# A change to a kernel

A Trainium2 kernel in Tile. Each change is traced through the code before it is run; then its result is given, and at the end why.

## The inputs

From the reference program:

~~~python
D_MODEL = 2048
BATCH = 1
SEQ = 512
DEPTH = 2
N_MIXERS = 2
N_RET_LAYERS = (DEPTH + 1) // 2
N_MLA_LAYERS = DEPTH // 2
EPS = 1e-6
ROPE_BASE = 10000.0
BLOCK = 128
RET_HEADS = 8
RET_DK = D_MODEL // RET_HEADS
RET_DV = 2 * RET_DK
RET_WIDTH = RET_HEADS * RET_DV
RET_QK = RET_HEADS * RET_DK
RET_IN = 2 * RET_QK + 2 * RET_WIDTH
MLA_HEADS = 16
MLA_NOPE = 128
MLA_ROPE = 64
MLA_V = 128
MLA_Q_RANK = 512
MLA_KV_RANK = 512
MLA_WIDTH = MLA_HEADS * MLA_V
MLA_IN = MLA_Q_RANK + MLA_KV_RANK + MLA_ROPE + MLA_WIDTH
kernel_name = "hybrid_retention_mla_adaln"
_drawn_inputs = setup_inputs
def setup_inputs(seed: int = 0) -> dict:
    key = jax.random.key(seed)
    ks = jax.random.split(key, 18)
    def w(k, shape, fan_in, gain=1.0):
        return jax.random.normal(k, shape, jnp.float32) * (gain * fan_in ** -0.5)
    def gain(k, shape):
        return 1.0 + 0.05 * jax.random.normal(k, shape, jnp.float32)
    x = jax.random.normal(ks[0], (BATCH, SEQ, D_MODEL), jnp.float32)
    c = jax.random.normal(ks[1], (BATCH, D_MODEL), jnp.float32)
    start = jax.random.randint(ks[2], (BATCH, 1), 0, 1024, dtype=jnp.int32)
    positions = start + jnp.arange(SEQ, dtype=jnp.int32)[None, :]
    return {
        "x": x,
        "c": c,
        "positions": positions,
        "ada_w": w(ks[3], (DEPTH, D_MODEL, 3 * D_MODEL), D_MODEL, 0.5),
        "ada_b": 0.01 * jax.random.normal(ks[4], (DEPTH, 3 * D_MODEL), jnp.float32),
        "norm_g": gain(ks[5], (DEPTH, D_MODEL)),
        "ret_w_in": w(ks[6], (N_RET_LAYERS, D_MODEL, RET_IN), D_MODEL),
        "ret_gn_g": gain(ks[7], (N_RET_LAYERS, RET_WIDTH)),
        "ret_w_out": w(ks[8], (N_RET_LAYERS, RET_WIDTH, D_MODEL), RET_WIDTH),
        "mla_w_in": w(ks[9], (N_MLA_LAYERS, D_MODEL, MLA_IN), D_MODEL),
        "mla_q_norm_g": gain(ks[10], (N_MLA_LAYERS, MLA_Q_RANK)),
        "mla_w_uq": w(ks[11], (N_MLA_LAYERS, MLA_Q_RANK, MLA_HEADS * (MLA_NOPE + MLA_ROPE)), MLA_Q_RANK),
        "mla_kv_norm_g": gain(ks[12], (N_MLA_LAYERS, MLA_KV_RANK)),
        "mla_w_ukv": w(ks[13], (N_MLA_LAYERS, MLA_KV_RANK, MLA_HEADS * (MLA_NOPE + MLA_V)), MLA_KV_RANK),
        "mla_w_out": w(ks[14], (N_MLA_LAYERS, MLA_WIDTH, D_MODEL), MLA_WIDTH),
        "final_norm_g": gain(ks[15], (D_MODEL,)),
    }
def setup_inputs(seed=0):
    import zlib
    import numpy as np
    out = dict(_drawn_inputs(seed))
    spreads = {}
    factors = {'ada_b': 5.757,
     'norm_g': 2.897,
     'ret_gn_g': 5.685,
     'mla_q_norm_g': 8.0,
     'mla_kv_norm_g': 8.0}
    for name, (base, spread) in spreads.items():
        noise = np.random.default_rng([zlib.crc32(name.encode()), seed]).standard_normal(out[name].shape)
        drawn = base * np.exp(spread * noise) if base else spread * noise
        out[name] = jnp.asarray(drawn.astype(out[name].dtype))
    for name, factor in factors.items():
        out[name] = (out[name] * factor).astype(out[name].dtype)
    return out
~~~

## The kernel

This version passes the check below. Parts that the changes do not touch are left out, as marked.

~~~python
import math
from contextlib import ExitStack, contextmanager
import concourse.bass as bass
import concourse.tile as tile
from concourse import mybir
from concourse.masks import make_causal_mask, make_identity
from concourse._compat import with_exitstack
F32 = mybir.dt.float32
F32R = mybir.dt.float32r
I32 = mybir.dt.int32
AF = mybir.ActivationFunctionType
ALU = mybir.AluOpType
AX = mybir.AxisListType
P = 128
T = 512
NT = T // P
D = 2048
KD = D // P
EPS = 1e-6
RH = 8
# ... lines 21 to 25 left out
def shape_constants():
# ... lines 27 to 32 left out
    gamma = 1.0 - np.exp2(-5.0 - np.arange(RH, dtype=np.float64))
# ... lines 34 to 58 left out
    out,
):
    nc = tc.nc
    PE, ACT, DVE, POOL = nc.tensor, nc.scalar, nc.vector, nc.gpsimd
    x, out = x[0], out[0]
    w_ret_in, w_ret_out = ret_w_in[0], ret_w_out[0]
    w_mla_in, w_uq, w_ukv, w_mla_out = mla_w_in[0], mla_w_uq[0], mla_w_ukv[0], mla_w_out[0]
    base = ctx.enter_context(tc.tile_pool(name="base", bufs=1))
    psum = ctx.enter_context(tc.tile_pool(name="psum", bufs=4, space=bass.MemoryType.PSUM))
    dram = ctx.enter_context(tc.tile_pool(name="dram", bufs=1, space=bass.MemoryType.DRAM))
# ... lines 69 to 75 stand in the diff
    gate_d = dram.tile([2, D], F32, name="gate_d")
    def big(name, dt=F32R):
        return base.tile([P, 2, T], dt, tag="big", bufs=16, name=name)
    def k4(name, dt=F32R):
        return base.tile([P, 2, T], dt, tag="k4", bufs=8, name=name)
    def k4b(name, dt=F32R):
        return base.tile([P, 2, T], dt, tag="k4b", bufs=4, name=name)
    def tmp(name, shape=(P, T)):
        return base.tile(list(shape), F32, tag="tmp", bufs=6, name=name)
    def acc(name):
        return psum.tile([P, T], F32, tag="acc", bufs=4, name=name)
    def aux(name):
        return psum.tile([P, T], F32, tag="aux", bufs=4, name=name)
    def small(name, n=1):
        return base.tile([P, n], F32, tag="small", bufs=24, name=name)
# ... lines 91 to 99 left out
    def rsqrt(src, n, mul, name):
        v = small(f"{name}_v", n)
        DVE.tensor_scalar(out=v, in0=src, scalar1=mul, scalar2=EPS, op0=ALU.mult, op1=ALU.add)
        r = small(f"{name}_r", n)
        POOL.tensor_tensor(out=r, in0=v, in1=mhalf[:, :n], op=ALU.pow)
        return r
    def split(src, hi, lo):
        ACT.copy(hi, src)
        DVE.tensor_sub(lo, src, hi.bitcast(F32))
    def load_w(parts, a, b, name, later=None, where=None):
        raw = base.tile([P, a, b], F32, tag="raw", bufs=3, name=f"{name}_raw")
        for dst, src in parts:
            nc.sync.dma_start(dst(raw), src)
        where = where or (("whi", 3), ("wlo", 3))
        hi, lo = (
            base.tile([P, a, b], F32R, tag=tag, bufs=n, name=f"{name}_{p}") for p, (tag, n) in zip(("hi", "lo"), where)
        )
        if later is None:
            split(raw, hi, lo)
        else:
            later.append(lambda: split(raw, hi, lo))
        return hi, lo
    def rows(w, u, n, c0, cn):
        return w[u * n * P : (u + 1) * n * P, c0 : c0 + cn].rearrange("(k p) n -> p k n", p=P)
    def whole(raw):
        return raw
# ... lines 126 to 129 left out
    def chunk(units, banks, lhs, rhs, evac, tail=1, order=None, seeded=False):
        nu, nb = len(units), len(banks)
# ... lines 132 to 134 left out
        for ui, (load, kts) in enumerate(units[: nu - tail]):
            w = load()
            steps = [(ki, b) for ki in range(len(kts)) for b in order]
            if ui == 0:
                steps = [(ki, b) for b in order for ki in range(len(kts))]
            for ki, b in steps:
                emit(w, kts, ki, b, ui == 0 and ki == 0, False)
            yield
        ws = [(load(), kts) for load, kts in units[nu - tail :]]
# ... lines 144 to 149 left out
    def run(gen, n=None, each=None):
        i = 0
        while n is None or i < n:
            if each is not None:
                each(i)
            if next(gen, StopIteration) is StopIteration:
# ... lines 156 to 169 left out
    vrows = tmp("vrows", (P, 2, P))
    DVE.memset(vrows[:, 1, :], 0.0)
    for r0, n, which, src in (
# ... lines 173 to 179 left out
    ):
        POOL.dma_start(vrows[r0 : r0 + n, which, :], src.rearrange("(r p) -> r p", p=P))
# ... lines 182 to 188 left out
    def modulate(i, ps_shift, ps_scale, k0, n):
        if ps_shift is not None:
            DVE.tensor_add(b_col[i][:, k0 : k0 + n], ps_shift, bias_c[i][:, k0 : k0 + n])
        if ps_scale is not None:
            s = small(f"mod{i}_{k0}", n)
            DVE.tensor_add(s, ps_scale, bias_c[i][:, KD + k0 : KD + k0 + n])
            return DVE.scalar_tensor_tensor(
                out=a_col[i][:, k0 : k0 + n], in0=s, scalar=1.0,
                in1=norm_c[i][:, k0 : k0 + n], op0=ALU.add, op1=ALU.mult,
            )
    def columns(ps, name):
        mc = small(name, 4)
        junk = tmp(f"{name}_d")
        for b in range(4):
            DVE.scalar_tensor_tensor(
                out=junk[:, b * P : (b + 1) * P], in0=ps[:, b * P : (b + 1) * P], scalar=1.0, in1=ident,
                op0=ALU.mult, op1=ALU.mult, accum_out=mc[:, b : b + 1],
            )
        return mc
    def make_h(i, kt, src, dst):
        sc, bi = a_col[i][:, kt : kt + 1], b_col[i][:, kt : kt + 1]
        ACT.activation(dst[:, 0, :], src, AF.Identity, bias=bi, scale=sc)
        hf = tmp(f"h{i}_{kt}f")
        ACT.activation(hf, src, AF.Identity, bias=bi, scale=sc)
# ... lines 213 to 215 left out
    def rotary_tables(cos, sin, col, signed, name, queue):
        pos_i = base.tile([P, T], I32, tag="tmp", bufs=6, name=f"{name}_pi")
# ... lines 218 to 220 left out
        DVE.tensor_scalar(out=r, in0=r, scalar1=rt[:, col : col + 1], scalar2=None, op0=ALU.mult)
        magic = 1.5 * 2.0**23
        DVE.tensor_scalar(out=k, in0=r, scalar1=1.0 / (2 * math.pi), scalar2=magic, op0=ALU.mult, op1=ALU.add)
        DVE.tensor_scalar(out=k, in0=k, scalar1=-magic, scalar2=None, op0=ALU.add)
        yield
        DVE.tensor_scalar(out=kh, in0=k, scalar1=magic * 2048, scalar2=None, op0=ALU.add)
        DVE.tensor_scalar(out=kh, in0=kh, scalar1=-magic * 2048, scalar2=None, op0=ALU.add)
        DVE.tensor_sub(k, k, kh)
        yield
        rest, step = 2 * math.pi, 2.0**-9
        for _ in range(4):
            part = math.floor(rest / step) * step
            rest -= part
            step *= 2.0**-12
            for q in (kh, k):
                DVE.scalar_tensor_tensor(out=r, in0=q, scalar=-part, in1=r, op0=ALU.mult, op1=ALU.add)
            yield
        lim = 3.1415925
        DVE.tensor_scalar(out=r, in0=r, scalar1=lim, scalar2=-lim, op0=ALU.min, op1=ALU.max)
        DVE.scalar_tensor_tensor(out=k, in0=r, scalar=-1.0, in1=r, op0=ALU.mult, op1=ALU.max)
        yield
        ACT.activation(sin, r, AF.Sin)
        ACT.activation(cos, k, AF.Sin, bias=rt[:, 3:4], scale=-1.0)
        if signed:
            DVE.tensor_scalar(out=sin, in0=sin, scalar1=rt[:, 2:3], scalar2=None, op0=ALU.mult)
# ... lines 246 to 258 left out
    def qk_parts(h, u):
        return [
            (lambda raw: raw[:, :, 0:256], rows(w_ret_in, u, 2, h * 256, 256)),
            (lambda raw: raw[:, :, 256:512], rows(w_ret_in, u, 2, 2048 + h * 256, 256)),
# ... lines 263 to 274 left out
    def first_load(kind, u):
        cn = 384 if kind == "g" else 512
        tags = (("k4b", 4), ("k4b", 4)) if kind == "g" else (("whi", 3), ("wlo", 3))
        raw = base.tile([P, 2, cn], F32, tag="raw", bufs=3, name=f"{kind}0_{u}_raw")
        c0 = {"v": 4096, "g": 8192}.get(kind)
        for dst, src in qk_parts(0, u) if kind == "qk" else [(whole, rows(w_ret_in, u, 2, c0, cn))]:
            nc.sync.dma_start(dst(raw), src)
        def prepare():
            hl = [base.tile([P, 2, cn], F32R, tag=t, bufs=n, name=f"{kind}0_{u}_{t}{i}") for i, (t, n) in enumerate(tags)]
            split(raw, *hl)
            loaded[kind, u] = hl
        return prepare
# ... lines 287 to 292 left out
    def add_row(am, aw, k, first):
        ck = cact[:, k : k + 1]
        if first:
            ACT.activation(am, aw[:, k % 2], AF.Identity, scale=ck)
        else:
            DVE.scalar_tensor_tensor(out=am, in0=aw[:, k % 2], scalar=ck, in1=am, op0=ALU.mult, op1=ALU.add)
    def sum_columns(u, am, rest=()):
        ps = aux(f"mc_{u}")
# ... lines 301 to 309 left out
    def swap(old, new):
        if old is not None:
            partial[old] = []
            for b, ps in enumerate(banks[old]):
                keep = l0p.tile([P, T], F32, tag="part", bufs=5, name=f"part_{old}_{len(loaded)}_{b}")
                ACT.copy(keep, ps)
                partial[old].append(keep)
        banks[new] = [acc(f"{new}0_{len(loaded)}_{b}") for b in range(4)]
        for b, keep in enumerate(partial.pop(new, ())):
            ACT.copy(banks[new][b], keep)
# ... lines 320 to 333 left out
    def behind(*engines):
        with ExitStack() as stack:
            for e in engines:
                ins = next((i for i in reversed(nc.cur_bb.bb.instructions) if i.engine == e), None)
                if ins is not None:
# ... lines 339 to 343 left out
    xs = [[big(f"x_{t}_{j}", F32) for j in range(2)] for t in range(NT)]
# ... lines 345 to 350 left out
    for i in range(NU):
        first_aw.append(queued(load_shift_scale, 0, i))
# ... lines 353 to 355 left out
    def square(t):
        ACT.activation(k4b(f"x_sq_{t}_0", F32), xs[t][0], AF.Square, accum_out=ss[t][:, 0:1])
        DVE.scalar_tensor_tensor(
            out=k4b(f"x_sq_{t}_1", F32), in0=xs[t][1], scalar=1.0, in1=xs[t][1], op0=ALU.mult, op1=ALU.mult,
# ... lines 360 to 364 left out
    def normalise(t):
        ACT.activation(xs[t][0], xs[t][0], AF.Identity, scale=norm[t])
        DVE.tensor_scalar(out=xs[t][1], in0=xs[t][1], scalar1=norm[t], scalar2=None, op0=ALU.mult)
    tables_d = dram.tile([2 * P, T], F32, name="tables_d")
# ... lines 369 to 382 left out
    def transpose(kt):
        ps = aux(f"xT_ps_{kt}")
# ... lines 385 to 390 left out
        return lambda: ACT.copy(xT[kt // 2][:, kt % 2, :], ps)
# ... lines 392 to 402 left out
    def make_first(u, mc):
# ... lines 404 to 411 left out
        for kt in (2 * u, 2 * u + 1):
            hT[kt] = big(f"hT_{kt}")
# ... lines 414 to 418 left out
    for u in range(NU):
# ... lines 420 to 459 left out
        else:
            for b, ps in enumerate(banks["v"]):
                st = tmp(f"v0_st{b}")
                queued(ACT.copy, st, ps)
                POOL.dma_start(v_d[b * P : (b + 1) * P, :], st)
# ... lines 465 to 467 left out
            for n, t in enumerate(ret_tables):
                POOL.dma_start(tables_d[n * P : (n + 1) * P, :], t)
# ... lines 470 to 477 left out
    def keep_rows(ps, dst_d, r0, name, func=AF.Identity, own=None):
        st = lpp.tile([P, T], F32, tag="st", bufs=2, name=name) if own is None else own(name)
        ACT.activation(st, ps, func)
        POOL.dma_start(dst_d[r0 : r0 + P, :], st)
# ... lines 482 to 490 left out
    def form_sums(u):
        e, o = (tmp(f"h_{2 * u + i}_f") for i in range(2))
# ... lines 493 to 499 left out
        for i in range(2):
            s = sums_tile(2 * u + i)
            split(f[:, 2 * i : 2 * i + 2, :], s[:, :, 0, :], s[:, :, 1, :])
            sums[2 * u + i] = s
    def form(n, u, b):
# ... lines 505 to 511 left out
    class Step:
        def __init__(self, load=None, prepare=None, multiply=None, follow=None, rows=0, sums=None, banks_free=False):
            self.units = [(load, prepare)] if load else []
            self.multiply, self.follow = multiply, follow or (lambda: None)
            self.rows, self.sums, self.banks_free = rows, sums, banks_free
            self.beside = {"load": [], "form": [], "multiply": []}
    def plain_steps(nu, kn, parts, cn, name, take, n, lhs, rhs, evac, **kw):
        banks = {}
        def step(u):
            w = {}
            def load():
                w["raw"] = base.tile([P, kn, cn], F32, tag="raw", bufs=3, name=f"{name}_{u}_r")
                for dst, src in parts(u):
                    nc.sync.dma_start(dst(w["raw"]), src)
            def prepare():
                w["hl"] = [
                    base.tile([P, kn, cn], F32R, tag=tag, bufs=3, name=f"{name}_{u}_{tag[1]}") for tag in ("whi", "wlo")
                ]
                split(w["raw"], *w["hl"])
            def multiply():
# ... lines 532 to 537 left out
                for ki, b in order:
                    last = u == nu - 1 and ki == kn - 1
                    mm3(banks[b], lhs(w["hl"], ki, u * kn + ki, b), rhs(w["hl"], ki, u * kn + ki, b), u + ki == 0, last)
# ... lines 541 to 544 left out
            return Step(load, prepare, multiply, follow, **{k: v(u) for k, v in kw.items()})
        return [step(u) for u in range(nu)]
# ... lines 547 to 549 left out
    def raw_tile(shape, name):
        turn[0] += 1
        if turn[0] % 2:
            return base.tile(shape, F32, tag="raw", bufs=3, name=f"{name}_r")
# ... lines 554 to 558 left out
    def seven_steps(h):
        x_, s_, y_, z_, m1, m4, m5 = ([None] * 2 for _ in range(7))
        def block(kt, j):
            return wvg[kt * P : (kt + 1) * P, j, h * T : (h + 1) * T]
        def product(banks, n, u, w, first):
            for b in range(2):
                a = form(n, u, b)
# ... lines 566 to 568 left out
        def put_by(ps, name):
            m = tmp(name)
            ACT.copy(m, ps)
            return m
        def step(second, u):
            n = f"vg{h}_{int(second)}{u}"
            w = {}
            def load():
                e_shape = [P, T] if second else [P, 2, T]
                if second:
                    w["o"], w["e"] = raw_tile([P, 2, T], f"{n}o"), raw_tile(e_shape, f"{n}e")
                    nc.sync.dma_start(w["o"], block(2 * u + 1, slice(0, 2)))
                    nc.sync.dma_start(w["e"], block(2 * u, 1))
                else:
                    w["e"], w["o"] = raw_tile(e_shape, f"{n}e"), raw_tile([P, 2, T], f"{n}o")
                    nc.sync.dma_start(w["e"], block(2 * u, slice(0, 2)))
                    nc.sync.dma_start(w["o"], block(2 * u + 1, slice(0, 2)))
            def prepare():
                e, o = w["e"], w["o"]
                if not second:
                    eh, el = part_tiles([P, 2, T], f"{n}e")
                    DVE.tensor_sub(e[:, 1, :], e[:, 1, :], e[:, 0, :])
                    ACT.copy(eh, e)
                    DVE.tensor_sub(o[:, 1, :], o[:, 1, :], e[:, 1, :])
                    DVE.tensor_sub(o[:, 0, :], o[:, 0, :], o[:, 1, :])
                    DVE.tensor_sub(el, e, eh.bitcast(F32))
                    oh, ol = part_tiles([P, 2, T], f"{n}o")
                    ACT.copy(oh, o)
                    DVE.tensor_sub(ol, o, oh.bitcast(F32))
                    w["b11"], w["t1"] = halves((eh, el), 2)
                    w["t4"], w["t2"] = halves((oh, ol), 2)
                else:
                    oh, ol = part_tiles([P, 2, T], f"{n}o")
                    ACT.copy(oh, o)
                    DVE.tensor_sub(e, o[:, 1, :], e)
                    DVE.tensor_sub(ol, o, oh.bitcast(F32))
                    eh, el = part_tiles([P, T], f"{n}e")
                    ACT.copy(eh, e)
                    DVE.tensor_sub(el, e, eh.bitcast(F32))
                    w["b21"], w["b22"] = halves((oh, ol), 2)
                    w["t3"] = (eh, el)
            def multiply():
# ... lines 611 to 623 left out
            def follow():
# ... lines 625 to 633 left out
                if second and u == KD // 2 - 1:
                    for b in range(2):
                        keep_rows(x_[b], v_d, h * T + b * P, f"v{h}_st{b}")
                    for b in range(2):
                        keep_rows(s_[b], g_d, h * T + b * P, f"g{h}_st{b}", AF.Silu, tmp)
                    for b in range(2):
                        r0 = h * T + (2 + b) * P
                        DVE.tensor_add(m4[b], m4[b], y_[b])
                        POOL.dma_start(v_d[r0 : r0 + P, :], m4[b])
                        DVE.tensor_add(m5[b], m5[b], y_[b])
                        ACT.activation(m5[b], m5[b], AF.Silu)
                        POOL.dma_start(g_d[r0 : r0 + P, :], m5[b])
            return Step(load, prepare, multiply, follow, rows=int(second and (u % 2 == 1 or (h > 5 and u > 0))))
        return [step(second, u) for second in (False, True) for u in range(KD // 2)]
    def qk_parts_of(h):
        return lambda u: qk_parts(h, u)
    def in_turn(i):
        return None if i % 2 else tmp
    steps = plain_steps(
# ... lines 653 to 656 left out
    for h in range(1, RH):
        if h < 6:
            steps += plain_steps(
                8, 2, qk_parts_of(h), 512, f"qk{h}", acc, 4,
                lambda w, ki, kt, b: w_block(w, ki, b), lambda w, ki, kt, b: act_row(hT[kt]),
                lambda b, ps, h=h: keep_rows(ps, qk_d, (4 * h + b) * P, f"qk{h}_st{b}", own=in_turn(b)),
# ... lines 663 to 666 left out
        steps += seven_steps(h)
    ripe, summed, clock = [], [], [0]
    def later_modulation(pool, pieces, tags=("bm", "bw")):
        for i, sect, part in pieces:
# ... lines 671 to 673 left out
            for k in range(KD):
# ... lines 675 to 678 left out
                def add(aw=aw, am=am, k=k, what=(name, i, sect, part, am)):
                    ck = cact[:, k : k + 1]
                    if k == 0:
                        DVE.tensor_scalar(out=am, in0=aw, scalar1=ck, scalar2=None, op0=ALU.mult)
                    else:
                        DVE.scalar_tensor_tensor(out=am, in0=aw, scalar=ck, in1=am, op0=ALU.mult, op1=ALU.add)
                    if k == KD - 1:
                        ripe.append((clock[0], what))
                yield add
    def sum_modulation(age=2):
        while ripe and clock[0] - ripe[0][0] >= age:
            name, i, sect, part, am = ripe.pop(0)[1]
            if sect < 2:
# ... lines 692 to 696 left out
                summed.append((name, i, sect, part, None, ps))
                continue
            for j in range(2):
# ... lines 700 to 702 left out
                brow = tmp(f"{name}_brow{j}")
                POOL.dma_start(brow[0:1, :], ada_b[i : i + 1, sect * D + n0 : sect * D + n0 + 512])
                summed.append((name, i, sect, n0, brow, ps))
    def use_modulation():
        while summed:
            name, i, sect, part, brow, ps = summed.pop(0)
            if sect < 2:
                mc = ps[:, 0:8]
                modulate(i, mc if sect == 0 else None, mc if sect == 1 else None, part * 8, 8)
                continue
            row = tmp(f"{name}_row{part}")
            DVE.tensor_add(row[0:1, :], ps[0:1, :], brow[0:1, :])
            POOL.dma_start(gate_d[i : i + 1, part : part + 512], row[0:1, :])
    pools = {}
    def l1_tile(tag, bufs, name, shape=(P, T), dt=F32):
        return pools["l1"].tile(list(shape), dt, tag=tag, bufs=bufs, name=name)
    def odd(name):
# ... lines 720 to 726 stand in the diff
        DVE.tensor_mul(t1, b1, sin if second else cos)
        DVE.tensor_mul(t2, b2, cos if second else sin)
        (DVE.tensor_add if second else DVE.tensor_sub)(t1, t1, t2)
        split(t1, dst[:, 0, :], dst[:, 1, :])
    def retention(h, own, own2=None):
        raws, sg, qk, v, s_hl, aside, ys, yn = {}, [], [], [], [], {}, [], []
        def fetch(key, tag, src_d, r0):
            raws[key] = l1_tile(tag, 4, f"{key}_{h}_r")
            nc.sync.dma_start(raws[key], src_d[r0 : r0 + P, :])
        def load_qk(n):
            for j in range(2):
                fetch(f"qk{n}{j}", "ld", qk_d, (4 * h + 2 * n + j) * P)
        def load_decay():
            aside["dec"] = l1_tile("dec", 1, f"dec_{h}")
# ... lines 741 to 747 stand in the diff
                nc.sync.dma_start(sg[j], g_d[h * T + j * P : h * T + (j + 1) * P, :])
        def rope(n, j):
            dst = (own2 or own)(f"qk_{h}_{n}_{j}p")
            rope_half(raws[f"qk{n}0"], raws[f"qk{n}1"], j == 1, dst, f"rope_{h}_{n}_{j}")
            qk.append(dst)
        def scores():
            aside["s"] = []
            for m in range(NT):
                n = T - m * P
                ps = aux(f"s_{h}_{m}")
# ... lines 758 to 760 left out
                aside["s"].append(ps)
        def decay_scores():
            for m, ps in enumerate(aside["s"]):
                n = T - m * P
                st = tmp(f"s_{h}_{m}f")
                DVE.tensor_mul(st[:, :n], ps[:, :n], aside["dec"][:, :n])
                if m < 3:
                    dst = k4b(f"sT_{h}_{m}")
                    s_hl.append((dst[:, 0, :n], dst[:, 1, :n]))
                    if m == 1:
                        spare = dst
                else:
                    s_hl.append((spare[:, 0, 384:512], spare[:, 1, 384:512]))
                split(st[:, :n], *s_hl[m])
        def split_v():
            for t in range(NT):
                v.append(own(f"v_{h}_{t}"))
                split(raws[f"v{t}"], v[t][:, 0, :], v[t][:, 1, :])
        def values():
            for i in range(NT):
# ... lines 781 to 784 left out
                ys.append(ps)
        def group_norm():
            stats = small(f"bn_{h}", 2 * NT)
            for i in range(NT):
                st = l1_tile("st6", 4, f"st_{h}_{i}", (P, 6))
# ... lines 790 to 795 left out
            DVE.scalar_tensor_tensor(
                out=nmr, in0=stats.rearrange("p (i s) -> p i s", s=2)[:, :, 0], scalar=-1.0, in1=r,
                op0=ALU.mult, op1=ALU.mult,
            )
            for i in range(NT):
                y = l1_tile("yn", 4, f"yn_{h}_{i}")
                ACT.activation(y, ys[i], AF.Identity, bias=nmr[:, i : i + 1], scale=r[:, i : i + 1])
                yn.append(y)
        def gate():
            if h > 0:
                for y, g in zip(yn, sg):
                    DVE.tensor_mul(y, y, g)
        def transposes():
            aside["yT"] = []
            for j in range(4):
                ps = aux(f"yT_{h}_{j}")
# ... lines 812 to 841 stand in the diff
            for kind, fn in piece.items():
                block[first + i].beside[kind].append(fn)
# ... lines 844 to 850 stand in the diff
        block += plain_steps(
            8, 2, qk_parts_of(h), 512, f"qk{h}", acc, 4,
# ... lines 853 to 859 stand in the diff
    light(block, ())
    steps += block
    heads = [retention(0, k4), retention(1, k4, odd)]
    x1 = []
    ss1 = [small(f"x1_ss{t}", 4) for t in range(NT)]
    NU1 = 4
    def x1_block(t, r):
        if not x1:
            x1.extend([k4(f"x1_{t_}_{j}", F32) for j in range(2)] for t_ in range(NT))
        return x1[t][r // 2][:, r % 2, :]
    o1_banks = {}
    def seed(n, r, t):
        o1_banks[n, r, t] = (aux if n == 3 and r in (1, 2) else acc)(f"o1_{n}_{r}_{t}")
        if n > 0:
# ... lines 874 to 880 stand in the diff
    def load_gate(r):
        o1_gates[r] = l1_tile("sg", 5, f"o1_gate{r}")
        nc.sync.dma_start(o1_gates[r], gate_d[0][r * T : (r + 1) * T].partition_broadcast(P))
    def x1_out(r, t):
        g, v = tmp(f"o1_g{r}_{t}"), x1_block(t, r)
        DVE.tensor_mul(g, o1_banks[3, r, t], o1_gates[r])
        DVE.tensor_add(v, g, o1_res[t, r])
# ... lines 888 to 903 stand in the diff
            w.append(base.tile([P, kn, cn], F32, tag="raw", bufs=3, name=f"o1_{n}_{r}_{u}_r"))
            nc.sync.dma_start(w[0], rows(w_ret_out[2 * n * T : 2 * (n + 1) * T], u, kn, r * T, cn))
        def prepare():
            hl = [base.tile([P, kn, cn], F32R, tag=t, bufs=b, name=f"o1_{n}_{r}_{u}_{t}{i}") for i, (t, b) in enumerate(where)]
            split(w[0], *hl)
            w[:] = hl
        return w, (load, prepare)
    def o1_product(n, w, kt, ki, t, r, cols=slice(0, T), last=False):
        hi, lo = o1_in[n, kt // 2]
        a = tuple(p[:, kt % 2, t * P : (t + 1) * P] for p in (hi, lo))
# ... lines 914 to 919 left out
    def round_steps(n, r, done):
        res = []
        for u in range(NU1):
            w, unit = o1_unit(n, r, u, 2, T)
            step = Step()
            step.units = [unit]
            def multiply(u=u, w=w):
# ... lines 927 to 937 left out
            step.multiply, step.follow = multiply, follow
            res.append(step)
        return res
    def go_on(n, r, after):
        def done(t):
            if after is None:
                o1_banks[n + 1, r, t] = o1_banks[n, r, t]
                return
            keep_sums(n, r, t)
            seed(n, after, t)
        return done
    for n in range(3):
        block = []
        cols = range(4) if n % 2 == 0 else range(3, -1, -1)
# ... lines 952 to 958 stand in the diff
    order = [(r, t) for r in range(2) for t in range(NT)]
    for u in range(4):
        step = Step()
        step.units = [[wide[0]], [wide[1]], [wide[2], wide[4]], [wide[3], wide[5]]][u]
        step.units = [unit for _, unit in step.units]
        step.multiply = lambda u=u: [
            o1_product(3, wide[u][0], u, 0, t, r, slice(r * T, (r + 1) * T)) for r, t in order
        ]
        block.append(step)
    for t in range(NT):
        step = Step()
        step.units = [wide[u][1] for u in (6, 7)] if t == 0 else []
        step.multiply = lambda t=t: [one_token(t, r) for r in range(2)]
        step.follow = lambda t=t: (x1_out(0, t), x1_out(1, t), x1_token(t))
        block.append(step)
    def one_token(t, r):
        if (t, r) == (3, 1):
            queued(h2_pair, 0, 0, 8)
        for u in range(4, 8):
            o1_product(3, wide[u][0], u, 0, t, r, slice(r * T, (r + 1) * T), u == 7)
    def write_whole(t):
        some = o1_in[3, 0][0]
        o1_banks[3, 2, t] = aux(f"o1_3_2_{t}")
        PE.matmul(o1_banks[3, 2, t], some[:, 0, 0:P], some[:, 0, :], start=True, stop=True)
    for t in range(NT):
# ... lines 984 to 992 stand in the diff
    block[1].banks_free = True
# ... lines 994 to 1009 stand in the diff
            ps = aux(f"x1T_{tp}_{kt}")
            for ki in range(2):
                for t in (2 * tp, 2 * tp + 1):
                    k_ = kt + ki
                    o = ki * 256 + (t % 2) * P
                    PE.transpose(
                        ps[:, o : o + P],
                        x1[t][k_ // 8][:, (k_ % 8) // 4, (k_ % 4) * P : (k_ % 4 + 1) * P],
                        ident,
                    )
            for ki in range(2):
                k_ = kt + ki
                if h2[k_] is None:
                    h2[k_] = big(f"h2_{k_}")
                sc, bi = a_col[1][:, k_ : k_ + 1], b_col[1][:, k_ : k_ + 1]
                src = ps[:, ki * 256 : (ki + 1) * 256]
                hi, lo = (h2[k_][:, a, tp * 256 : (tp + 1) * 256] for a in range(2))
                hf = tmp(f"h2f_{tp}_{k_}")[:, :256]
                ACT.activation(hi, src, AF.Identity, bias=bi, scale=sc)
                if ki == 0:
                    ACT.activation(hf, src, AF.Identity, bias=bi, scale=sc)
                else:
                    DVE.tensor_scalar(out=hf, in0=src, scalar1=sc, scalar2=bi, op0=ALU.mult, op1=ALU.add)
                DVE.tensor_sub(lo, hf, hi.bitcast(F32))
    def x1_token(t):
        s1 = small(f"x1_s1_{t}")
        DVE.tensor_reduce(out=s1, in_=ss1[t], axis=AX.X, op=ALU.add)
        r = rsqrt(s1, 1, 1.0 / D, f"x1_{t}")
        ACT.activation(x1[t][0], x1[t][0], AF.Identity, scale=r)
        DVE.tensor_scalar(out=x1[t][1], in0=x1[t][1], scalar1=r, scalar2=None, op0=ALU.mult)
        if t == 3:
            h2_pair(0, 8, KD)
            h2_pair(1, 0, KD)
    def all_rows():
        yield from later_modulation(lpp, [(i, s_, n) for i, s_ in ((0, 2), (1, 0)) for n in range(2)])
        while "l1" not in pools:
# ... lines 1046 to 1059 stand in the diff
    n_loaded = 3
    n_prepared = prepare_for(0)
    for b in range(4):
        queued(keep_rows, qk0[b], qk_d, b * P, f"qk0_st{b}", AF.Identity, in_turn(b))
    for b in range(3):
        queued(keep_rows, g0[b], g_d, b * P, f"g0_st{b}", AF.Silu, tmp)
    for i, step in enumerate(steps):
        clock[0] = i
        if i == n_p:
            lp.__exit__(None, None, None)
            l1 = tc.tile_pool(name="l1", bufs=1)
            pools["l1"] = l1.__enter__()
            with behind(S_):
                for n, name in enumerate(("cos", "sin")):
                    rotary.append(rot(pools["l1"], name))
                    nc.sync.dma_start(rotary[n], tables_d[n * P : (n + 1) * P, :])
        with behind(S_):
            while n_loaded < min(n_prepared + 3, len(loads)):
                loads[n_loaded]()
                n_loaded += 1
            for load in step.beside["load"]:
                load()
        n_prepared += prepare_for(i + 1)
        with behind(V_, A_):
            use_modulation()
            for form_ in step.beside["form"]:
                form_()
        with behind(T_):
            if step.banks_free:
                sum_modulation()
        with behind(T_):
            step.multiply()
        with behind(T_):
            for multiply in step.beside["multiply"]:
                multiply()
        with behind(V_, A_):
# ... lines 1096 to 1098 left out
            if step.sums is not None:
                form_sums(step.sums)
        if i + 1 < len(steps):
            for _ in range(steps[i + 1].rows):
                with behind(S_):
                    fetched += [f for f in (next(later, None),) if f is not None]
        with behind(V_, A_, T_):
            step.follow()
    assert next(later, None) is None and not fetched and not ripe and not summed
    l1.__exit__(None, None, None)
    def out_projection(
        tile_, src_d, w, gate, res, name, keep, stage_out, first_hooks, after_token, once=False, seeded=False, final=True
    ):
# ... lines 1112 to 1114 left out
        def lhs(w_, ki, kt, t):
            hi, lo = w_[1]
            return hi[:, kt % 2, t * P : (t + 1) * P], lo[:, kt % 2, t * P : (t + 1) * P]
        def evac(t, r, ps):
            dst = keep[t][r // 2][:, r % 2, :]
            if not final:
                ACT.copy(dst, ps)
                return
            if r not in gates:
                gates[r] = tile_("gate", f"{name}_gate{r}")
                nc.sync.dma_start(gates[r], gate[r * T : (r + 1) * T].partition_broadcast(P))
            xr = tile_("res", f"{name}_xr{r}_{t}")
            nc.sync.dma_start(xr, res[t * P : (t + 1) * P, r * T : (r + 1) * T])
            g = tmp(f"{name}_g{r}_{t}")
# ... lines 1129 to 1132 left out
        def parts(r, u):
            r = 0 if once else r
            if u not in ins:
                ins[u] = (
                    base.tile([P, 2, T], F32, tag="raw", bufs=3, name=f"{name}_in{u}") if once
                    else big(f"{name}_in{u}", F32)
                )
                nc.sync.dma_start(ins[u], src_d[u * 2 * P : (u + 1) * 2 * P, :].rearrange("(k p) n -> p k n", p=P))
            if (r, u) not in split_ins:
                own = big if once else k4b
                hi, lo = own(f"{name}_h{r}_{u}"), own(f"{name}_l{r}_{u}")
                split(ins[u], hi, lo)
                split_ins[r, u] = (hi, lo)
# ... lines 1146 to 1149 left out
        def bank(f, r, t):
            ps = f(f"{name}_{r}_{t}")
            if seeded:
                if f is aux:
                    some = parts(0, 0)[0]
                    PE.matmul(ps, some[:, 0, 0:P], some[:, 0, :], start=True, stop=True)
                ACT.copy(ps, keep[t][r // 2][:, r % 2, :])
# ... lines 1157 to 1174 left out
        run(
            chunk(
                [
                    (lambda u=u: unit(2, u, 1, 2 * T, 2 * (("big", 16),) if nk - 4 <= u < nk - 2 else None), [u])
# ... lines 1179 to 1186 left out
    def next_row():
        clock[0] += 1
        with behind(V_, S_):
# ... lines 1190 to 1192 left out
            fetched[:] = [f for f in (next(later, None),) if f is not None]
# ... lines 1194 to 1197 left out
    def low_rank(c0, g_c, name):
        cn = [None] * NT
        def evac(t, ps):
            junk = tmp(f"{name}_sq{t}")
# ... lines 1202 to 1205 left out
            ACT.activation(cn[t], ps, AF.Identity, scale=r)
# ... lines 1207 to 1212 left out
        def finish_():
            res = []
            for j in range(4):
# ... lines 1216 to 1219 left out
                ACT.activation(dst[:, 0, :], ps, AF.Identity, scale=g_c[:, j : j + 1])
                f = tmp(f"{name}T_{j}f")
                DVE.tensor_scalar(out=f, in0=ps, scalar1=g_c[:, j : j + 1], scalar2=None, op0=ALU.mult)
                DVE.tensor_sub(dst[:, 1, :], f, dst[:, 0, :].bitcast(F32))
                res.append(dst)
# ... lines 1225 to 1228 left out
    for _ in rotary_tables(cos2, sin2, 1, True, "mla", nc.sync):
        pass
    fin_kv = low_rank(512, kvn_c, "ckv")
    def rope_quads(ps, name):
        sw, t1 = tmp(f"{name}_sw"), tmp(f"{name}_t1")
        for qd in range(4):
            ACT.copy(sw[32 * qd : 32 * qd + 32, :], ps[32 * (qd ^ 1) : 32 * (qd ^ 1) + 32, :])
# ... lines 1236 to 1239 left out
    def rope_keys(ps):
        split(rope_quads(ps, "kr"), kr[:, 0, :], kr[:, 1, :])
    def rope_queries(ps, dst, name):
        t1 = rope_quads(ps, name)
        for s in range(2):
            own, other = (slice(64 * (s ^ j), 64 * (s ^ j) + 64) for j in range(2))
            ACT.copy(dst[own, s, :], t1[own, :])
            DVE.tensor_sub(dst[other, s, :], t1[own, :], dst[own, s, :].bitcast(F32))
    kr = big("kr")
    def kr_unit(u):
        raw = base.tile([P, 8, 64], F32, tag="raw", bufs=3, name=f"kr_raw{u}")
        nc.sync.dma_start(raw, rows(w_mla_in, u, 8, 1024, 64))
        hi = base.tile([P, 8, 2, 64], F32R, tag="whi", bufs=3, name=f"kr_hi{u}")
        lo = base.tile([P, 8, 2, 64], F32R, tag="wlo", bufs=3, name=f"kr_lo{u}")
        for j in range(2):
            split(raw, hi[:, :, j, :], lo[:, :, j, :])
        return hi, lo
# ... lines 1257 to 1274 left out
    assert next(later, None) is None and not fetched and not ripe and not summed
    later = later_modulation(l2p, [(1, 2, n) for n in range(2)])
    for gi in range(4):
        def g2_evac(b, ps, gi=gi):
            sgs = l2p.tile([P, T], F32, tag="sg", bufs=3, name=f"sgs_{gi}_{b}")
            ACT.activation(sgs, ps, AF.Silu)
            r0 = (gi * 4 + b) * P
            POOL.dma_start(sg2_d[r0 : r0 + P, :], sgs)
# ... lines 1283 to 1295 left out
    scale = 192.0**-0.5
    def attention(h, qn, qr, kn, v, s):
        pn = []
        for i in range(NT):
# ... lines 1300 to 1308 left out
            DVE.tensor_scalar(out=nb, in0=mx, scalar1=-scale, scalar2=None, op0=ALU.mult)
            p_ = l2p.tile([P, T], F32, tag="pp", bufs=5, name=f"p_{h}_{i}")
            sm = small(f"sm_{h}_{i}")
            ACT.activation(p_[:, :n], ps[:, :n], AF.Exp, bias=nb, scale=scale, accum_out=sm)
            rs = small(f"rs_{h}_{i}")
            DVE.reciprocal(rs, sm)
            DVE.tensor_scalar(out=p_[:, :n], in0=p_[:, :n], scalar1=rs, scalar2=None, op0=ALU.mult)
            pn.append(p_)
# ... lines 1317 to 1320 left out
        for j, ms in ((0, (0,)), (1, (1, 3)), (2, (2,))):
# ... lines 1322 to 1326 left out
            split(ptb[j][:, :w], pt[j][:, 0, :w], pt[j][:, 1, :w])
# ... lines 1328 to 1338 left out
        sg = l2p.tile([P, T], F32, tag="sg", bufs=3, name=f"sg2_{h}")
        nc.sync.dma_start(sg, sg2_d[h * P : (h + 1) * P, :])
        o2 = l2p.tile([P, T], F32, tag="o2", bufs=2, name=f"o2_{h}")
        DVE.tensor_mul(o2, po, sg)
        POOL.dma_start(o2_d[h * P : (h + 1) * P, :], o2)
        yield
    def pair_tiles(pr):
        qn = [big(f"qn_{pr}_{s}") for s in range(2)]
        qr = big(f"qr_{pr}")
        kn = [big(f"kn_{pr}_{s}") for s in range(2)]
        v = [base.tile([P, 2, 2, 256], F32R, tag="big", bufs=16, name=f"v2_{pr}_{j}") for j in range(2)]
        return qn, qr, kn, v
    def uq_chunk(pr, qn, qr):
        def unit(u):
            raw = base.tile([P, 2, 384], F32, tag="raw", bufs=3, name=f"uq_raw{pr}_{u}")
            nc.sync.dma_start(raw, rows(w_uq, u, 2, pr * 384, 384))
            hi = base.tile([P, 2, 384], F32R, tag="whi", bufs=3, name=f"uq_hi{pr}_{u}")
            lo = base.tile([P, 2, 384], F32R, tag="wlo", bufs=3, name=f"uq_lo{pr}_{u}")
            r4 = raw.rearrange("p k (s n) -> p k s n", s=2)
            for o0, n, i0 in ((0, 128, 0), (256, 64, 128)):
                split(
                    r4[:, :, :, i0 : i0 + n],
                    *(a[:, :, o0 : o0 + 2 * n].rearrange("p k (s n) -> p k s n", s=2) for a in (hi, lo)),
                )
            return hi, lo
        def evac(b, ps):
            if b < 2:
                split(ps, qn[b][:, 0, :], qn[b][:, 1, :])
# ... lines 1367 to 1372 left out
    def ukv_chunk(pr, kn, v):
# ... lines 1374 to 1384 left out
        def evac(b, ps):
            if b < 2:
                split(ps, kn[b][:, 0, :], kn[b][:, 1, :])
            elif b % 2 == 1:
                j = (b - 2) // 2
                split(vb[j].rearrange("p (t n) -> p t n", t=2), v[j][:, :, 0, :], v[j][:, :, 1, :])
# ... lines 1391 to 1417 left out
    def l2_tile(kind, name):
        tag, bufs = {"res": ("pp", 5), "gate": ("sg", 3), "final": ("o2", 2)}[kind]
        return l2p.tile([P, T], F32, tag=tag, bufs=bufs, name=name)
    fgs = {}
    def x2_out(t, r, v):
# ... lines 1423 to 1425 left out
        junk = tmp(f"x2_sq{t}_{r}")
        ACT.activation(junk, v, AF.Square, accum_out=ss2[t][:, r : r + 1])
        DVE.tensor_mul(v, v, fgs[r])
    def x2_token(t):
        s1 = small(f"x2_s1_{t}")
        DVE.tensor_reduce(out=s1, in_=ss2[t], axis=AX.X, op=ALU.add)
        r = rsqrt(s1, 1, 1.0 / D, f"x2_{t}")
        ACT.activation(x2[t][0], x2[t][0], AF.Identity, scale=r)
        DVE.tensor_scalar(out=x2[t][1], in0=x2[t][1], scalar1=r, scalar2=None, op0=ALU.mult)
# ... lines 1435 to 1444 left out
def kernel(**inputs):
# ... lines 1446 to 1455 left out
    for name, a in named:
        arrays[name] = a
        args.append(nc.dram_tensor(name, a.shape, _mybir.dt.from_np(a.dtype), kind="ExternalInput").ap())
    args.append(nc.dram_tensor("out_0_dram", (1, T, D), _mybir.dt.float32, kind="ExternalOutput").ap())
# ... lines 1460 to 1463 left out
~~~

## The check

Each version is built for the chip and then run in the instruction-level simulator with its race detector on. The run must end, and the outputs must be finite and agree with the reference within bounds. A version can fail by a data race, a semaphore race, a deadlock, NaN or inf, wrong values, a read of memory that it has not written, or a refusal by the build. The simulator fills memory that was never written with NaN and refuses most reads of bytes that still belong to an earlier tile. Tile gives a tile its slot at its first write; tiles of one tag take their slots in the order in which the code first writes them, while other ready work may be reordered; a deadlock over slots is found when the kernel is built.

## Change 1, to the kernel above

~~~diff
--- before.py
+++ after.py
@@ -69,7 +69,6 @@
     qk_d = dram.tile([RH * T, T], F32, name="qk_d")
     v_d = dram.tile([RH * T, T], F32, name="v_d")
     g_d = dram.tile([RH * T, T], F32, name="g_d")
-    y2_d = dram.tile([RH * T, T], F32, name="y2_d")
     x1_d = dram.tile([T, D], F32, name="x1_d")
     sg2_d = dram.tile([D, T], F32, name="sg2_d")
     o2_d = dram.tile([D, T], F32, name="o2_d")
@@ -720,7 +719,7 @@
         n_odd[0] += 1
         return l1_tile("odd1" if n_odd[0] > 2 else "odd0", 2, name, (P, 2, T), F32R)
     n_odd = [0]
-    rotary = []
+    rotary, o1_in = [], {}
     def rope_half(b1, b2, second, dst, name):
         cos, sin = rotary
         t1, t2 = (tmp(f"{name}_t{i}") for i in range(2))
@@ -741,7 +740,7 @@
             nc.sync.dma_start(aside["dec"], decay[h])
         def load_v():
             for t in range(NT):
-                fetch(f"v{t}", "yn", v_d, h * T + t * P)
+                fetch(f"v{t}", "vr", v_d, h * T + t * P)
         def load_gates():
             for j in range(4):
                 sg.append(l1_tile("sg", 5, f"sg_{h}_{j}"))
@@ -812,30 +811,39 @@
                 for i in range(NT):
                     PE.transpose(ps[:, i * P : (i + 1) * P], yn[i][:, j * P : (j + 1) * P], ident)
                 aside["yT"].append(ps)
-        def store():
+        def form_input():
             for j, ps in enumerate(aside["yT"]):
-                y2 = l1_tile("y2", 2, f"y2_{h}_{j}")
+                if j % 2 == 0:
+                    hi, lo = (big(f"o1_{p}{h}_{j}") for p in "hl")
+                    o1_in[h // 2, h % 2 * 2 + j // 2] = hi, lo
                 gn = gn_c[:, h * 4 + j : h * 4 + j + 1]
-                if h > 0:
-                    ACT.activation(y2, ps, AF.Identity, scale=gn)
+                hj, lj = hi[:, j % 2, :], lo[:, j % 2, :]
+                f = tmp(f"y2_{h}_{j}")
+                if h == 0:
+                    DVE.scalar_tensor_tensor(out=f, in0=ps, scalar=gn, in1=sg[j], op0=ALU.mult, op1=ALU.mult)
+                    ACT.copy(hj, f)
                 else:
-                    DVE.scalar_tensor_tensor(out=y2, in0=ps, scalar=gn, in1=sg[j], op0=ALU.mult, op1=ALU.mult)
-                r0 = (h * 4 + j) * P
-                POOL.dma_start(y2_d[r0 : r0 + P, :], y2)
+                    ACT.activation(hj, ps, AF.Identity, scale=gn)
+                    if j % 2:
+                        ACT.activation(f, ps, AF.Identity, scale=gn)
+                    else:
+                        DVE.tensor_scalar(out=f, in0=ps, scalar1=gn, scalar2=None, op0=ALU.mult)
+                DVE.tensor_sub(lj, f, hj.bitcast(F32))
         return [
             {"load": lambda: load_qk(0)},
             {"form": lambda: rope(0, 0)},
-            {"load": lambda: load_qk(1), "form": lambda: rope(0, 1)},
-            {},
+            {"form": lambda: rope(0, 1)},
+            {"load": lambda: load_qk(1)},
             {"form": lambda: rope(1, 0)},
-            {"load": load_decay, "form": lambda: rope(1, 1)},
-            {},
+            {"form": lambda: rope(1, 1)},
             {"multiply": scores},
+            {"load": load_decay},
             {"load": load_v, "form": decay_scores},
             {"load": load_gates, "form": split_v, "multiply": values},
             {"form": group_norm},
-            {"form": gate, "multiply": transposes},
-            {"form": store},
+            {"form": gate},
+            {"multiply": transposes},
+            {"form": form_input},
         ]
     def place(pieces, block, first):
         for i, piece in enumerate(pieces):
@@ -844,7 +852,7 @@
     def light(block, which):
         for i in which:
             block[i].rows = 1
-        for i in range(4):
+        for i in (2, 3):
             block[i].banks_free = True
     block = []
     for h in (6, 7):
@@ -853,7 +861,7 @@
             lambda w, ki, kt, b: w_block(w, ki, b), lambda w, ki, kt, b: act_row(hT[kt]),
             lambda b, ps, h=h: keep_rows(
                 ps, qk_d, (4 * h + b) * P, f"qk{h}_st{b}",
-                own=tmp if h == 6 else lambda name: l1_tile("yn", 4, name),
+                own=tmp,
             ),
         )
     n_p = len(steps)
@@ -874,7 +882,7 @@
             ACT.copy(o1_banks[n, r, t], x1_block(t, r))
     def keep_sums(n, r, t):
         ACT.copy(x1_block(t, r), o1_banks[n, r, t])
-    o1_res, o1_gates, o1_in = {}, {}, {}
+    o1_res, o1_gates = {}, {}
     def load_residual(r, t, tag):
         o1_res[t, r] = l1_tile(tag, 4, f"o1_xr{r}_{t}")
         nc.sync.dma_start(o1_res[t, r], x[t * P : (t + 1) * P, r * T : (r + 1) * T])
@@ -888,16 +896,6 @@
         junk = tmp(f"x1_sq{t}_{r}")
         ACT.activation(junk, v, AF.Square, accum_out=ss1[t][:, r : r + 1])
         POOL.dma_start(x1_d[t * P : (t + 1) * P, r * T : (r + 1) * T], v)
-    def o1_input(n, u):
-        raw = []
-        r0 = (4 * n + u) * 2 * P
-        def load():
-            raw.append(l1_tile("in", 1, f"o1_in{n}_{u}", (P, 2, T)))
-            nc.sync.dma_start(raw[0], y2_d[r0 : r0 + 2 * P, :].rearrange("(k p) n -> p k n", p=P))
-        def prepare():
-            o1_in[n, u] = big(f"o1_h{n}_{u}"), big(f"o1_l{n}_{u}")
-            split(raw[0], *o1_in[n, u])
-        return load, prepare
     def o1_unit(n, r, u, kn, cn, where=(("whi", 3), ("wlo", 3))):
         w = []
         def load():
@@ -952,7 +950,7 @@
         for r, after in zip(cols, [*cols[1:], None]):
             block += round_steps(n, r, go_on(n, r, after))
         heads += [retention(2 * n + 2 + i, big) for i in range(2)]
-        light(block, (0, 1, 2, 3, 4, 6, 7, 11, 12, 13, 15))
+        light(block, (0, 2, 3, 4, 6, 7, 10, 11, 12, 14, 15))
         steps += block
     block = round_steps(3, 3, lambda t: x1_out(3, t)) + round_steps(3, 2, lambda t: (x1_out(2, t), seed(3, 1, t)))
     wide = [o1_unit(3, 0, u, 1, 2 * T, 2 * (("big", 16),) if u in (4, 5) else (("whi", 3), ("wlo", 3))) for u in range(8)]
@@ -984,9 +982,9 @@
         block[2].beside["multiply"].append(lambda t=t: write_whole(t))
         block[3].beside["form"].append(lambda t=t: ACT.copy(o1_banks[3, 2, t], x1_block(t, 2)))
         block[5].beside["form"].append(lambda t=t: seed(3, 0, t))
-        block[0].beside["load"].append(lambda t=t: load_residual(3, t, "yn"))
+        block[0].beside["load"].append(lambda t=t: load_residual(3, t, "vr"))
         block[2].beside["load"].append(lambda t=t: load_residual(2, t, "ld"))
-        block[5].beside["load"].append(lambda t=t: load_residual(0, t, "yn"))
+        block[5].beside["load"].append(lambda t=t: load_residual(0, t, "vr"))
         block[9].beside["load"].append(lambda t=t: load_residual(1, t, "ld"))
     for r, i in ((3, 0), (2, 2), (0, 5), (1, 6)):
         block[i].beside["load"].append(lambda r=r: load_gate(r))
@@ -994,16 +992,6 @@
     steps += block
     for h, pieces in enumerate(heads):
         place(pieces, steps, n_p + 16 * (h // 2) + 4 * (h % 2))
-    for n in range(4):
-        for u in range(4):
-            load, prepare = o1_input(n, u)
-            i = n_p + 16 * (n + 1) + u
-            if u < 2:
-                steps[i - 2].beside["load"].append(load)
-                steps[i].units.append((None, prepare))
-            else:
-                steps[i - 1].beside["load"].append(load)
-                steps[i - 1].beside["form"].append(prepare)
     h2 = [None] * KD
     def h2_pair(tp, k0, k1):
         for kt in range(k0, k1, 2):
@@ -1046,14 +1034,14 @@
             yield None
         yield from later_modulation(pools["l1"], [(1, 1, n) for n in range(2)], ("odd1", "odd0"))
     later = all_rows()
-    loads = [load for step in steps for load, _ in step.units if load is not None]
+    loads = [load for step in steps for load, _ in step.units]
     fetched = []
     def prepare_for(i):
         units = steps[i].units if i < len(steps) else ()
         with behind(V_, A_):
             for _, prepare in units:
                 prepare()
-        return sum(load is not None for load, _ in units)
+        return len(units)
     with behind(S_):
         for load in loads[:3]:
             load()
~~~

### Trace

**Step 1. Hunks in order.**
- `y2_d` leaves the DRAM pool.
- `o1_in` is created beside `rotary`, before `retention`; its later definition goes.
- `load_v` moves from tag `yn` to new l1 tag `vr` (4 bufs).
- `store` (tag `y2`, 2 bufs, DMA out) becomes `form_input`, which writes `big` pairs and `tmp` tiles from aux banks.
- The piece list grows from 13 to 14 entries and several pieces move.
- `banks_free` is set on steps 2 and 3 of a block instead of 0 to 3.
- The qk7 rows stage through `tmp`, not `yn`.
- `o1_input` (tag `in`, 1 buf of [P,2,T]) and its placement loop go.
- The `light` indices change; residuals 3 and 0 use `vr`.
- `loads` and `prepare_for` drop the None case.

**Step 2. Names and indices.** The old reader took rows `(4 * n + u) * 2 * P` + k·128, and the old writer wrote `(h * 4 + j) * P`. With h = 2n+q, 8n+4q+j = 8n+2u+k gives u = 2q + j//2 and k = j%2. The new key `o1_in[h // 2, h % 2 * 2 + j // 2]` with `hi[:, j % 2, :]` is that mapping. For h=7, j=3 it gives key (3,3), half 1. `hi, lo` are bound at j=0 and j=2 and reused at j=1 and j=3. The printed lines no longer mention `y2_d` or `o1_input`; left-out lines cannot be checked.

**Step 3. Is each pair written before its first product?** Count steps from n_p. Head h starts at 16(h//2)+4(h%2), and `form_input` is piece 13. Heads 0 to 7 form at 13, 17, 29, 33, 45, 49, 61, 65. Round n starts at 16(n+1), with unit u first used at 16(n+1)+u.
- Round 0: unit 0 at 16 (formed 13), unit 2 at 18 (formed 17).
- Round 1: unit 0 at 32 (29), unit 2 at 34 (33).
- Round 3: unit 0 at 64 (61), unit 2 at 66 (65). `write_whole` reads `o1_in[3, 0]` at 66.

The form phase precedes the multiply phase and every pair has at least one step in hand.

**Step 4. `big`, 16 slots, first block.** The `hT` tiles fill all 16 slots, so can head 0 get four at step 13? qk7 runs at steps 8 to 15 with kt = 2u+ki. By the end of step 12 it has used hT_0 to hT_9 for the last time in the printed code, so ten slots come free through earlier PE work. Head 0 takes four. At 17 all `hT` are finished; head 1's four and head 2's first rope tile join head 0's four.

**Step 5. `big`, middle rounds.** Round 0's eight tiles last until unit u's last use at 28+u.
- Step 22: 8 + head 2 qk 4 + head 3 qk 2 = 14, before scores of head 2.
- Step 25: head 2's qk went at 22. Live: 8 + head 2 v 4 + head 3 qk 3, then its fourth: 16 exactly.
- Step 29: head 2's v went at 25, head 3's qk at 26, unit 0 at 28. Live: 6 + form_input 4 + head 3 v 4 = 14.
- Step 33: round 1's units 0 and 1 (4), head 3's four, head 4's one: 9.

Steps 41 and 57 repeat the 16. The peak fits with none spare, and no tile there waits for a release later in the code.

**Step 6. `big`, last block.** Eight input tiles plus four for `wide` units 4 and 5 make 12. `h2_pair(0, 0, 8)` is queued in the last token step and wants eight. Input units 0 and 1 serve kt 0 to 3, finished at step 75, so 4 spare + 4 freed = 8. This fits too.

**Step 7. PSUM aux, 4 banks.** Within a pair at offsets 0 and 4:
- scores 6, read 8; values 9, read 10; transposes 12, read 13;
- second head: scores 10, read 12; values 13, read 14; transposes 16, read 17.

At 10, 12 and 13 the reader is in the form phase and the new writer in the multiply phase of the same step. `sum_modulation` runs at 18 and 19, after the read at 17, and its banks are read at 19 and 20, before scores at 22. In the last block it runs at 65, after head 7's form; `use_modulation` reads at 66 before `write_whole` takes four banks. In the first block it runs at 2 and 3, before scores at 6. Could delaying from step 0 gather too many sums? Earlier `banks_free` arguments are in left-out lines. The two late (1,0) pieces take one `ps` each. The passing code fits its batch at step 0, whose possible sizes in piece order are 1 or 3 within four banks if only the first (1,0) piece is in it, and one more still fits.

**Step 8. `sg`, 5 slots.** Head 0's gates load at 9 and are now read at 13. Head 1's `load_gates` is also at 13, in the earlier load phase. Its first tile takes the fifth slot; its second waits on the sync queue for DVE's read of `sg[0]` by head 0. Can that read wait for the queue? It needs transposes from 12 and a `tmp` slot. The DVE work before it includes `prepare_for(14)`, whose weight load was issued about step 11, ahead of the gates. No cycle. Other heads release at `gate` (piece 11); head 7's go at 63, before `load_gate` at 64.

**Step 9. Other l1 tags.** `ld`: qk0 at piece 0, read by 2; qk1 at piece 3, read by 5; the next head's two arrive at its 0, equal to 4. Live four. Both ropes of n=0 read only `qk0*`, so moving `load_qk(1)` later starves nothing. `dec`: loaded 7, read 8; next head 11, 12. `vr`: 8, 9; residual 3 at 64, read at 67; residual 0 at 69. `yn`: 10 to 12, next 14 to 16. Space per partition: +4·2 KiB for `vr`, −2·2 for `y2`, −4 for `in`: zero.

**Step 10. Modulation rows.** Eleven flags per block remain, 33 for 32 rows. The sixteenth is index 4 of the second block, added about step 36 and summed at 50. The thirty-second is index 14 of the third, step 62, summed at 65 with age 3 against 2. The consuming call at 66 precedes the h2 work at 79. The exact line running `fetched` is left out, but one step later would still give age 2. `odd0`/`odd1` of head 1 are read by scores at 10, before these rows.

**Step 11. Operands.** ACT and DVE read PSUM; the Trainium skill's PSUM page allows this, and warns that both engines on one bank at once collide. Here both read `ps`, but Tile orders same-bank pairs of engines. Each DVE instruction that reads PSUM has one PSUM tensor input: `ps` with `sg[j]` for head 0, `ps` alone otherwise. `lj` is f minus rounded `hj`, the same split form as in `make_h`; head 0 keeps the gate product, other heads were gated in `gate`. `hj` and `lj` land in SBUF F32R tiles, written by rounding instructions.

**Step 12. `tmp` and loads.** Each f is read by the next subtraction. qk7's four staging tiles at step 15 are released by POOL DMAs that depend on nothing later, and head 7 reads those rows only from 52. With `o1_input` gone, the printed unit constructors all supply a load, so `len(units)` counts the same thing.

**Step 13. Weighing.** No fault was met. The riskiest new access is `form_input` taking `big` slots among live `hT` and round tiles; the peak of 16 at step 25 is closed by head 2's scores at 22 releasing its qk tiles. Second is the gate wait at 13, closed by the weight load issued earlier. The forecast is a pass, with residual risk in left-out aux users and slots.

Verdict before the run: it passes the check (chance of passing: 86 in 100).

### Result

The version passed the check. It also gave the right result on a Trainium2 chip.

## Why change 1 passed

A near version deadlocked:

~~~text
DeadlockException: Deadlock detected!
Tile qk7_st0_8571 (needed by I-8572, InstActivation from kernel.py::479) is waiting for a slot of tag 'yn' of pool 'l1' (bufs=4); all of that tag's slots are held by yn_1_0_8502, yn_1_1_8504, yn_1_2_8506, yn_1_3_8508.
Tile o1_0_1_0_r_8642 (needed by I-8643, InstDMACopy from kernel.py::903) is waiting for a slot of tag 'raw' of pool 'base' (bufs=3); all of that tag's slots are held by o1_0_0_1_r_8475, o1_0_0_2_r_8534, o1_0_0_3_r_8583.
Tile o1_0_0_0_8593 (needed by I-8594, InstMatmult from kernel.py::915) is waiting for a slot of tag 'acc' of pool 'psum' (bufs=4); all of that tag's slots are held by qk7_0_8051, qk7_1_8052, qk7_2_8053, qk7_3_8054.
[cut]
~~~

From that version to this one:

~~~diff
--- before.py
+++ after.py
@@ -741,5 +741,5 @@
         def load_v():
             for t in range(NT):
-                fetch(f"v{t}", "yn", v_d, h * T + t * P)
+                fetch(f"v{t}", "vr", v_d, h * T + t * P)
         def load_gates():
             for j in range(4):
@@ -862,5 +862,5 @@
             lambda b, ps, h=h: keep_rows(
                 ps, qk_d, (4 * h + b) * P, f"qk{h}_st{b}",
-                own=tmp if h == 6 else lambda name: l1_tile("yn", 4, name),
+                own=tmp,
             ),
         )
@@ -983,7 +983,7 @@
         block[3].beside["form"].append(lambda t=t: ACT.copy(o1_banks[3, 2, t], x1_block(t, 2)))
         block[5].beside["form"].append(lambda t=t: seed(3, 0, t))
-        block[0].beside["load"].append(lambda t=t: load_residual(3, t, "yn"))
+        block[0].beside["load"].append(lambda t=t: load_residual(3, t, "vr"))
         block[2].beside["load"].append(lambda t=t: load_residual(2, t, "ld"))
-        block[5].beside["load"].append(lambda t=t: load_residual(0, t, "yn"))
+        block[5].beside["load"].append(lambda t=t: load_residual(0, t, "vr"))
         block[9].beside["load"].append(lambda t=t: load_residual(1, t, "ld"))
     for r, i in ((3, 0), (2, 2), (0, 5), (1, 6)):
~~~

The easiest place to break was the staging of head 7's q and k rows at step 15 (counted from `n_p`). `{"form": gate, "multiply": transposes}` became two pieces. Head 1 starts at step 4, so its `yn` tiles are written at 14 and read by its transposes at 16, one step later than before.

In the near version, `l1_tile("yn", 4, name)` asks at 15 for a fifth `yn` slot. Its message shows `qk7_st0` waiting while `yn_1_0` to `yn_1_3` hold all four. It also shows `o1_0_0_0` waiting for `acc` slots held by the four `qk7` banks. Step 16 runs `step.multiply()` before the transposes on the same PE queue. So staging waits on the transposes, they stand behind the product, and the product waits for banks that staging must empty. The `raw` wait is likely a consequence.

`own=tmp` removes the first link: the staging tiles leave through POOL DMAs and need no later PE work. In the old kernel, gate and transposes were both piece 11. Head 1's transposes therefore came at 15, ahead of `step.follow()`, and protected the same `yn` staging. The rule comes from the message and the code order.

The trace in hindsight. The forecast was right. Steps 9 and 12 decided it: `yn` runs "next 14 to 16", and qk7's staging tiles "depend on nothing later". The trace never joined these two facts, and step 13 ranked `big` slots as the riskiest access instead.

Step 10 is false in "index 4 of the second block, added about step 36". Eleven flags precede that block, so the sixteenth row is its fifth flag, index 6, about step 38. The sum at 50 stands.

Step 7 guessed about left-out sum lines and earlier `banks_free` arguments: "whose possible sizes in piece order are 1 or 3". Step 10 also left open where `fetched` runs. The pass settles that neither these nor the exact 16-slot peak in step 5 deadlocks this build.

To carry over. When a piece that releases a pool tag moves a step later, list every other user of that tag, one-off staging copies included. Check that none asks for a slot before the release while also holding a PSUM bank that PE work queued ahead of the release needs.
